# A change to a kernel

A Trainium2 kernel in raw Bass. Each change is traced through the code before it is run; then its result is given, and at the end why.

## The inputs

From the reference program:

~~~python
D_MODEL = 1024
BATCH = 1
SEQ = 256
DEPTH = 1
MEM_LEN = 256
HEAD_DIM = 128
ATTN_HEADS = 6
ATTN_KV_HEADS = 2
ATTN_GROUP = ATTN_HEADS // ATTN_KV_HEADS
WINDOW = 128
BLOCK = 128
ROPE_DIM = HEAD_DIM // 4
ROPE_THETA = 500000.0
LRU_WIDTH = 768
LRU_BLOCKS = 6
LRU_BLOCK_W = LRU_WIDTH // LRU_BLOCKS
CONV_WIDTH = 4
CONV_LEFT = CONV_WIDTH // 2
LRU_C = 8.0
MEM_HEADS = 4
N_BRANCH = 3
PEER_HEADS = 8
PEER_KEYS = 128
PEER_EXPERTS = PEER_KEYS * PEER_KEYS
PEER_QDIM = 256
PEER_HALF = PEER_QDIM // 2
PEER_TOPK = 16
PEER_CHUNK = 128
EPS = 1e-6
NEG_INF = -1e30
ATTN_Q_W = ATTN_HEADS * HEAD_DIM
ATTN_KV_W = ATTN_KV_HEADS * HEAD_DIM
MEM_Q_W = MEM_HEADS * HEAD_DIM
GATE_W = N_BRANCH * D_MODEL
IN_W = ATTN_Q_W + 2 * ATTN_KV_W + 2 * LRU_WIDTH + MEM_Q_W + GATE_W
DEPTH_2 = 2
N_MIXERS = 2
D_FF = 4 * D_MODEL
RMS_EPS = 1e-6
NEG_INF_2 = -1e30
GDN_HEADS = D_MODEL // 128
GDN_DK = 128
GDN_DV = 128
GDN_CONV = 5
GDN_CHUNK = 64
GDN_QKV = GDN_HEADS * (2 * GDN_DK + GDN_DV)
def setup_inputs(seed=0):
    out = dict(first_inputs(seed))
    for name, value in second_inputs(seed + 1).items():
        if name != "x":
            out[name + "_2"] = value
    return out
def setup_inputs(seed=0):
    import zlib
    import numpy as np
    out = dict(_drawn_inputs(seed))
    spreads = {}
    factors = {'g_mix': 2.789,
     'g_mem': 7.456,
     'gate_b': 6.191,
     'attn_sink': 64.0,
     'lru_br': 8.0,
     'lru_bi': 6.516,
     'norm_mix_2': 3.122,
     'norm_final_2': 23.495,
     'rel_bias_2': 50.368,
     'gdn_norm_w_2': 16.45,
     'g_ffn': 8.0,
     'norm_mlp_2': 8.0,
     'dswa_w_in_2': 2.858,
     'dswa_w_out_2': 2.842}
    for name, (base, spread) in spreads.items():
        noise = np.random.default_rng([zlib.crc32(name.encode()), seed]).standard_normal(out[name].shape)
        drawn = base * np.exp(spread * noise) if base else spread * noise
        out[name] = __import__('jax').numpy.asarray(drawn.astype(out[name].dtype))
    for name, factor in factors.items():
        out[name] = (out[name] * factor).astype(out[name].dtype)
    return out
~~~

## The kernel

This version passes the check below. Parts that the changes do not touch are left out, as marked.

~~~python
from contextlib import ExitStack
import numpy as np
import concourse.bass as bass
from concourse import mybir
F32 = mybir.dt.float32
I32 = mybir.dt.int32
U32 = mybir.dt.uint32
F32R = mybir.dt.float32r
ALU = mybir.AluOpType
ACT = mybir.ActivationFunctionType
AX = mybir.AxisListType
P = 128
S = 256
TT = S // P
D = 1024
KC = D // P
RING = 4
UNIT = 2048
# ... lines 19 to 27 left out
PEER_H, TOPK, KEYS = 8, 16, 128
GDN_H = 8
# ... lines 30 to 94 left out
    before = (i[:, None] <= i[None, :]).astype(np.float32)
# ... lines 96 to 113 left out
        self.sem, self.n, self.turn = sem, 0, 0
# ... lines 115 to 120 left out
        self.start, self.each, self.turn = self.n, each, i * each
    def leave(self, turns):
        assert self.n - self.start == self.each, (self.n - self.start, self.each)
        self.n, self.turn = self.start + turns * self.each, 0
# ... lines 125 to 139 left out
    def __init__(self, k, at=0):
        self.k, self.at = k, at
# ... lines 142 to 145 left out
def halves(ap):
    return ap.rearrange("p (a b) -> p a b", a=2)
# ... lines 148 to 161 left out
def stream(k, sp, until):
    until = min(until, UNITS)
    u = k.issued
    def load(slot, unit):
        sp.dma_start(k.ring[:, slot, :], k.weights[bass.ds(unit, 1), :, :].rearrange("a p n -> p (a n)"))\
          .then_inc(k.w_loaded[slot], 16)
# ... lines 168 to 186 left out
def loaded(k, pe, u, turn=0):
    pe.wait_ge(k.w_loaded[u % RING], 16 * (u // RING + 1) + turn * 16)
def slot(k, u):
    return k.ring[:, u % RING, :].rearrange("p (c n) -> p c n", c=8)
def unit_T(k, pe, u, srcT, out, turn=0):
    loaded(k, pe, u, turn)
    w = slot(k, u)
    for nb in range(2):
        for c in range(8):
            last = pe.matmul(out[:, nb * S:(nb + 1) * S], w[:, c, nb * P:(nb + 1) * P], srcT[:, c, :],
                             start=(c == 0), stop=(c == 7))
    last.then_inc(k.unit_done, 1)
def unit_N(k, pe, u, srcT, out, turn=0, first=True, final=True):
    loaded(k, pe, u, turn)
    w = slot(k, u)
    for tt in range(TT):
        for c in range(8):
            last = pe.matmul(out[tt], srcT[:, c, tt * P:(tt + 1) * P], w[:, c, :],
                             start=(first and c == 0), stop=(final and c == 7))
# ... lines 206 to 214 stand in the diff
    dve.wait_ge(k.hi_ready, turn + (u - k.whole_units + 1))
    dve.tensor_tensor(k.ring_lo[:, u % RING, :], k.ring[:, u % RING, :], plain(k.w_hi[:, u % 2, :]), ALU.subtract).then_inc(k.lo_ready, 1)
def unit_parts(k, u):
    return [ap.rearrange("p (c n) -> p c n", c=8) for ap in (k.w_hi[:, u % 2, :], k.ring_lo[:, u % RING, :])]
def split_ready(k, pe, u, n, turn=0):
# ... lines 220 to 225 left out
    for tt in range(TT):
# ... lines 227 to 233 left out
def unit_T_split(k, pe, u, h_hi, h_lo, out, turn=0):
    hi, lo = unit_parts(k, u)
    for nb in range(2):
# ... lines 237 to 243 left out
def unit_T_wide(k, pe, u, h_hi, h_both, banks, turn=0):
    hi, lo = unit_parts(k, u)
    split_ready(k, pe, u, 0, turn)
    for nb in range(2):
# ... lines 248 to 255 left out
class Seam:
# ... lines 257 to 259 left out
        self.at = 4 * n
        self.rest_at = 4 * (n - k.queries)
        self.steps = 2 * (n - k.doubles)
        at = 48 + 8 * (n % 2)
# ... lines 264 to 273 left out
    def round_hi(self, act, j):
        act.wait_ge(self.k.x_turned, self.at + j + 1)
        for c in range(2):
            n = 2 * j + c
            last = act.activation(self.k.hT_hi[:, n, :], self.k.ps[self.banks[j]][:, c * S:(c + 1) * S], ACT.Copy,
                                  scale=self.gcol[:, n:n + 1])
# ... lines 280 to 291 left out
        for tt in range(TT):
# ... lines 293 to 302 left out
    def unit(self, pe, u, out, early):
# ... lines 304 to 328 left out
        part(2, range(early, 4)).then_inc(k.unit_done, 1)
class QuerySeam(Seam):
# ... lines 331 to 337 left out
    def copy(self, act, j):
        act.wait_ge(self.k.x_turned, self.at + j + 1)
        for c in range(2):
            n = 2 * j + c
            last = act.activation(self.k.hT[:, n, :], self.k.ps[self.banks[j]][:, c * S:(c + 1) * S], ACT.Copy,
                                  scale=self.gcol[:, n:n + 1])
# ... lines 344 to 346 left out
        for tt in range(TT):
# ... lines 348 to 350 left out
class DoubleSeam(Seam):
    def __init__(self, k, gcol, banks):
# ... lines 353 to 355 left out
        self.x_sums, self.w_sums, self.mean, self.inner, self.both, self.product = (
            k.small[:, 4 * n:4 * n + 4] for n in range(6))
        self.roots, self.spare = k.small[:, 24:28], k.small[:, 28:29]
        self.one = carve(k, 8 * D, TT, P)
        (self.weighed, self.x_squared, self.w_squared, self.factor_ready, self.root_ready, self.one_ready) = (
            ctx_sem(k, "double_" + n) for n in ("weighed", "x_squared", "w_squared", "factor", "root", "one"))
    def squares(self, act, dh, tt):
        at, n = slice(dh * 512, (dh + 1) * 512), 2 * dh + tt
# ... lines 364 to 370 left out
    def factors(self, dve, own):
        raw, m, e, both = self.inner[:, 0:2], self.mean[:, 0:2], self.product[:, 0:2], self.both
# ... lines 373 to 387 left out
        dve.reciprocal(both[:, 2:4], e).then_inc(self.factor_ready, 1)
        dve.wait_ge(self.root_ready, 1)
        for tt in range(TT):
            last = dve.tensor_scalar(self.one[:, tt, :], self.k.ident, self.roots[:, 2 + tt:3 + tt], None, ALU.mult)
        last.then_inc(self.one_ready, 1)
    def take_root(self, act):
        act.wait_ge(self.factor_ready, 1)
        act.activation(self.roots, self.both, ACT.Sqrt).then_inc(self.root_ready, 1)
    def normed(self, dve):
        for tt in range(TT):
# ... lines 398 to 410 left out
class LastNorm:
# ... lines 412 to 416 left out
        self.added, self.at = k.x_added, 4 * k.seams
# ... lines 418 to 426 left out
        at = slice(half * 512, (half + 1) * 512)
# ... lines 428 to 445 left out
    def scale_right(self, act, tt):
        act.wait_ge(self.root_ready, self.steps_at + tt + 1)
        act.activation(self.k.x[:, tt, 512:D], self.w[:, tt, 512:D], ACT.Copy,
                       scale=self.root[:, tt:tt + 1]).then_inc(self.scaled, 1)
    def store(self, sp):
        for tt in range(TT):
# ... lines 452 to 455 left out
    for tt in range(TT):
# ... lines 457 to 466 left out
def ctx_sem(k, name):
    return k.stack.enter_context(k.nc.semaphore(name))
def col(k, name, n=1, at=0):
    return k.cols[:, COL[name] + at:COL[name] + at + n]
# ... lines 471 to 501 left out
def done_mark(k, pe, sem):
    pe.matmul(k.ps[7][0:1, 511:512], k.ident[:, 0:1], k.ident[:, 0:1], start=True, stop=True).then_inc(sem, 1)
# ... lines 504 to 517 left out
    m.free = lay.at
    start = 2 * FF // P * S
    at = -(-m.free // P) * P - start
# ... lines 521 to 527 left out
def projections(k):
    m, ps, U = k.mix, k.ps, FIRST
# ... lines 530 to 549 left out
    parts = [
# ... lines 551 to 560 left out
    with k.nc.Block() as block:
# ... lines 562 to 572 left out
        def _(pe):
# ... lines 574 to 605 left out
            for name, units, turned, src, _ in parts:
                for n in range(units):
                    bank = acc[use % 2]
# ... lines 609 to 625 left out
        def _(act):
# ... lines 627 to 638 left out
            def high(n):
# ... lines 640 to 642 left out
                for j in range(4):
                    act.wait_ge(k.turned, 4 * n + j + 1)
                    for i in range(2):
                        last = act.activation(dst[0][:, 2 * j + i, :], turn_ps[j][:, i * S:(i + 1) * S], ACT.Copy,
                                              scale=g[:, 2 * j + i:2 * j + i + 1])
# ... lines 648 to 654 left out
            for name, units, _, _, dst in parts:
                for n in range(units):
# ... lines 657 to 660 left out
                    act.activation(dst(n), halves(acc[use % 2][:, :]), func).then_inc(acc_out, 1)
# ... lines 662 to 669 left out
                    if use == 9:
                        act.wait_ge(lam_abs, 1)
                        act.activation(soft[1], soft[0], ACT.Exp, scale=-1.0).then_inc(lam_exp, 1)
                    use += 1
        @block.vector
        def _(dve):
            def rows(n):
                dve.wait_ge(k.squares, TT * (n + 1))
                own.up(dve.tensor_scalar(st[n][:, 2:4], st[n][:, 0:2], 1.0 / D, EPS, ALU.mult, ALU.add))
                own.settle(dve)
                dve.reciprocal(st[n][:, 4:6], st[n][:, 2:4]).then_inc(k.mean_ready, 1)
                dve.wait_ge(k.root_ready, n + 1)
                for tt in range(TT):
                    dve.tensor_scalar(scaled_rows[n][:, tt, :], opened[n][0][:, tt, :], st[n][:, 6 + tt:7 + tt], None,
                                      ALU.mult).then_inc(k.scaled, 1)
            def low(n):
# ... lines 686 to 696 left out
            def angles():
# ... lines 698 to 704 left out
                both = range(2)
# ... lines 706 to 779 left out
def attention(k):
    m, ps, U = k.mix, k.ps, FIRST
# ... lines 782 to 809 left out
    with k.nc.Block() as block:
# ... lines 811 to 884 left out
        def _(act):
# ... lines 886 to 895 left out
            def gate_tanh(n):
                act.wait_ge(k.unit_done, gate_place(n) + 1)
                for b in range(2):
                    act.activation(k.gatesT[:, 2 * n + b, :], acc[n % 2][:, b * S:(b + 1) * S], ACT.Tanh,
                                   scale=0.5, bias=k.half_b[:, 2 * n + b:2 * n + b + 1]).then_inc(gate_out, 1)
# ... lines 901 to 1069 left out
def flat(ap):
    return ap.rearrange("p h s -> p (h s)")
def merge(k, seam):
    ps, U = k.ps, FIRST
# ... lines 1074 to 1091 left out
    with k.nc.Block() as block:
# ... lines 1093 to 1096 left out
        def _(pe):
# ... lines 1098 to 1112 left out
            for nb in range(8):
# ... lines 1114 to 1118 left out
                parts = (("hi", branch_hi), ("lo", branch_hi), ("hi", lambda c: branch_lo[:, c, :]))
                def part_of(n, b):
                    lo, end = chunks[b]
                    bank = ps[2 * (nb % 2) + b // 2][:, (b % 2) * S:(b % 2 + 1) * S]
# ... lines 1123 to 1153 left out
            for n in range(1, 4):
                bank = out_bank[n]
# ... lines 1156 to 1222 left out
GROUPS = S // GROUP_T
# ... lines 1224 to 1233 left out
def peer(k, begin, seam):
    ps, U = k.ps, FIRST
    F, Q = U["peer"], U["peer_q"]
# ... lines 1237 to 1245 left out
    top = lay.take(TT, PEER_H, TOPK)
# ... lines 1247 to 1269 left out
    before = k.whole_units
# ... lines 1271 to 1274 left out
    bank = [ps[2 + g % 6] for g in range(GROUPS)]
# ... lines 1276 to 1393 left out
    def scalar(act):
# ... lines 1395 to 1399 left out
        for h in range(PEER_H + 1):
# ... lines 1401 to 1403 left out
            if h >= 1:
                act.wait_ge(score_mm, h)
                for tt in range(TT):
                    last = act.activation(sc[:, h - 1, tt].rearrange("p q k -> p (q k)"),
                                          ps[2 + (h - 1) % 2][:, tt * S:(tt + 1) * S], ACT.Copy,
                                          scale=begin.roots[:, tt:tt + 1])
# ... lines 1410 to 1429 left out
        for j in range(EARLY_R):
# ... lines 1431 to 1434 left out
            if j == 2:
                act.activation(flat(k.hT), flat(scaled), ACT.Copy).then_inc(scaled_here, 1)
# ... lines 1437 to 1439 left out
        act.activation(slotsT[:, 0:2, :], halves(ps[4][:, :]), ACT.Copy).then_inc(slots_ready, 1)
# ... lines 1441 to 1471 left out
    def vector(dve):
        low_done = [0]
        def low():
# ... lines 1475 to 1493 left out
        def factor():
# ... lines 1495 to 1506 left out
        dve.tensor_tensor(scaled, k.hT[:, :, :], over(begin.spread, KC), ALU.mult).then_inc(query_scaled, 1)
        for h in range(PEER_H):
            if h == 1:
                dve.wait_ge(k.rounded_out, k.rounds + 1)
                dve.wait_ge(k.x_saved, 16)
                dve.tensor_tensor(k.x_r[:, :], flat(scaled), plain(flat(k.hT_hi)), ALU.subtract).then_inc(h_split, 1)
# ... lines 1513 to 1530 left out
        first = top[:, :, :, 0:1].to_broadcast([P, TT, PEER_H, TOPK])
        dve.tensor_tensor(shifted, top, first, ALU.subtract).then_inc(shift_ready, 1)
# ... lines 1533 to 1539 left out
        parts = index_f.rearrange("p t (h q) a -> p t h q a", q=2)
# ... lines 1541 to 1631 left out
def gdn_layout(k):
    g = k.gdn = Kernel()
    lay = Layout(k, 0)
    H = GDN_H
    g.qkvT = lay.take(3 * H, S)
    g.zT = lay.take(H, S)
    g.A = lay.take(H, 4, P)
# ... lines 1639 to 1650 left out
    SYS = 4 * H
# ... lines 1652 to 1663 left out
    g.product = spare[:, 0:2 * P]
def gdn_project(k, seam):
    g, ps, U, H = k.gdn, k.ps, FIRST, GDN_H
# ... lines 1667 to 1684 left out
    (ab_here, ab_mm, gdn_raw, conv_ready, silu_done, square_ready, norm_mm, inv_ready, inv_root, spread_inv,
     inv_used, pick_ready, dt_abs, dt_exp, ab_act, ab_round, ab_split, cum_here, sums_mm, sums_ready, sums_exp,
     g_turned, rows_round, zeros_set, picks_made, rates_ready, inv_clear, inv_halves, first_z_out) = (ctx_sem(k, n) for n in names)
    g.scaled, g.evacuated, g.first_z_out, g.cleared = inv_used, gdn_raw, first_z_out, zeros_set
    SYS = 4 * H
# ... lines 1690 to 1696 left out
    def silu(act, n):
        act.wait_ge(conv_ready, n + 1)
        pair = flat(g.qkvT[:, 2 * n:2 * n + 2, :])
        act.activation(pair, pair, ACT.Silu).then_inc(silu_done, 1)
        if n < 8:
            act.wait_ge(silu_done, n + 1)
            if n >= 2:
                act.wait_ge(norm_mm, n - 1)
            act.activation(flat(square[:, n % 2]), pair, ACT.Square).then_inc(square_ready, 1)
# ... lines 1706 to 1715 left out
    g.silu, g.silu_done, g.conv_side, g.conv_sides = silu, silu_done, conv_side, sides
# ... lines 1717 to 1733 left out
    def tensor(pe):
# ... lines 1735 to 1773 left out
        for n in range(10):
# ... lines 1775 to 1781 left out
            if n == 7:
                pe.wait_ge(sums_ready, 1)
                pe.transpose(turned_G, g.G.rearrange("p s h -> p (s h)"), k.ident).then_inc(g_turned, 1)
# ... lines 1785 to 1792 left out
    def scalar(act):
# ... lines 1794 to 1804 left out
        for n in range(12):
# ... lines 1806 to 1809 left out
            for b in range(2):
                act.activation(g.qkvT[:, 2 * n + b, :], halves(ps[n % 2][:, :])[:, b, :], ACT.Copy,
                               scale=taps[:, middle + b:middle + b + 1])
# ... lines 1813 to 1827 left out
            if n == 3:
                act.wait_ge(ab_mm, 2)
                act.activation(th, b_of, ACT.Tanh, scale=0.5).then_inc(ab_act, 1)
            if n == 4:
                act.wait_ge(dt_abs, 1)
                act.activation(soft[1], soft[0], ACT.Exp, scale=-1.0).then_inc(dt_exp, 1)
            if n == 8:
# ... lines 1835 to 1838 left out
                for s in range(4):
                    last = act.activation(g.row_parts[0][0:SYS, s, :], turned_G, ACT.Copy,
                                          scale=g.rows_of[:, s:s + 1])
# ... lines 1842 to 1844 left out
        act.activation(g.zT[:, 0:2, :], halves(ps[0][:, :]), ACT.Copy).then_inc(first_z_out, 1)
    def vector(dve):
# ... lines 1847 to 1875 left out
        def scale(n):
# ... lines 1877 to 1937 left out
        for m in range(H):
            scale(m)
# ... lines 1940 to 1942 left out
def gdn_solve(k, seam):
    g, ps, U, H = k.gdn, k.ps, FIRST, GDN_H
    B, Q, SYS = 32, P // 2, 4 * GDN_H
    Z = U["gdn_z"]
    by_sys = lambda ap: ap.rearrange("p h s n -> p (h s) n")
    A, V, VT = by_sys(g.A), by_sys(g.V), by_sys(g.VT)
# ... lines 1949 to 1954 stand in the diff
    lay = Layout(k, g.at_A)
    v1, state = lay.take(2 * H, P), lay.take(2 * H, P)
    rhs, v2 = g.kq.rearrange("p h (d n) -> p (h d) n", d=2), carve(k, g.at_v, 2 * H, P)
    lay = Layout(k, g.at_kdec + 2 * H * S)
    o, junk = lay.take(2 * H, P), lay.take(4, P)
    gated, from_state = carve(k, g.at_kdec, H, S), carve(k, g.at_kdec, 2 * H, P)
    oT = [k.spare_r[:, n * H * S:(n + 1) * H * S].rearrange("p (h s) -> p h s", h=H) for n in range(2)]
    o_sum, o_eps, o_inv, o_root = (k.small[:, n * 16:(n + 1) * 16] for n in range(4))
    names = ("decay_mm", "decays_ready", "keys_mm", "system_built", "third_turned", "solved_set",
             "kq_mm", "kq_out", "intra_ready", "pool_done", "z_out", "natural_mm", "natural_out", "leaf_side",
             "e_mm", "e_out", "d_mm", "half_done", "placed_V", "placed_VT", "wide_mm", "wide_out", "last_mm",
             "level_done", "v1_mm", "v1_out", "state_mm", "state_out", "ks_mm", "rhs_ready", "v2_mm", "v2_out",
             "o_mm", "eps_set", "o_square", "o_roots", "o_scaled", "o_turned", "o_gated", "o_round", "o_split", "qs_mm", "qs_out")
    (decay_mm, decays_ready, keys_mm, system_built, third_turned, solved_set, kq_mm, kq_out, intra_ready,
     pool_done, z_out, natural_mm, natural_out, leaf_side, e_mm, e_out, d_mm, half_done, placed_V, placed_VT,
     wide_mm, wide_out, last_mm, level_done, v1_mm, v1_out, state_mm, state_out, ks_mm, rhs_ready, v2_mm, v2_out,
     o_mm, eps_set, o_square, o_roots, o_scaled, o_turned, o_gated, o_round, o_split,
     qs_mm, qs_out) = (ctx_sem(k, "g_" + n) for n in names)
    own = k.steps
    RI, RA, KK, NAT = (ps[1], ps[0]), ps[2:4], ps[4:6], ps[6:8]
# ... lines 1975 to 1981 stand in the diff
        return slice(b * B, (b + n) * B)
    def banked(bank, n, at=slice(None)):
        return bank[at, :].rearrange("p (s n) -> p s n", n=n)
    def group(ap, q):
        return ap[:, 4 * q:4 * q + 4, :].rearrange("p c n -> p (c n)")
    def gpsimd(pool):
        pool.wait_ge(k.unit_done, Z + 1)
        pool.tensor_tensor(k.hT[:, :, :], plain(k.hT_hi[:, :, :]), plain(k.hT_lo[:, :, :]), ALU.add).then_inc(pool_done, 1)
        pool.wait_ge(system_built, H)
        pool.memset(V[:, :, B:P], 0.0).then_inc(pool_done, 1)
    def tensor(pe):
        def keys(h):
            pe.wait_ge(g.scaled, min(6 + h, H))
            if h >= 2:
                pe.wait_ge(system_built, h - 1)
            for tt in range(TT):
# ... lines 1998 to 2007 stand in the diff
            for n, src in enumerate((g.kT, g.vT)):
                for tt in range(TT):
                    last = pe.transpose(NAT[h % 2][:, (2 * n + tt) * P:(2 * n + tt + 1) * P],
                                        src[:, h, tt * P:(tt + 1) * P], k.ident)
            last.then_inc(natural_mm, 1)
        k.whole_units += WHOLE_Z
        for h in range(H):
            if h == 0:
                pe.wait_ge(g.evacuated, H + H // 2)
            elif h == 1:
                pe.wait_ge(g.first_z_out, 1)
# ... lines 2019 to 2026 left out
            pe.matmul(RI[h % 2][:, :], g.ident_r, flat(g.far_i), start=False, stop=True).then_inc(decay_mm, 1)
            keys(h)
        pe.wait_ge(decays_ready, H)
        for h in range(H):
            for tt in range(TT):
                c = slice(tt * P, (tt + 1) * P)
                at = (h % 2) * S + tt * P
                last = pe.matmul(ps[h // 2][:, at:at + P], g.kT[:, h, c], g.qT[:, h, c], start=True, stop=True)
            if h % 2:
# ... lines 2036 to 2047 stand in the diff
                for to, of in blocks:
                    last = pe.matmul(bank[rows(to), c * B:(c + 1) * B], A[rows(of), sys, rows(to)],
# ... lines 2050 to 2056 stand in the diff
                    if to == 2 or c % 4 < 2:
                        pe.matmul(bank_t[rows(to), c * B:(c + 1) * B], sideV[rows(to), sys, :],
                                  side_E[batch][rows(to), c, :], start=True, stop=True)
            for c in range(16):
                sys = 16 * batch + c
                for to, of in blocks:
                    if to == 0 or c % 4 >= 2:
                        last = pe.matmul(bank[rows(of), c * B:(c + 1) * B], side_E[batch][rows(to), c, :],
                                         sideV[rows(to), sys, :], start=True, stop=True)
            last.then_inc(d_mm, 1)
        def level6_e(batch, bank):
            for c in range(8):
                sys, to = 8 * batch + c, slice(c % 2 * Q, c % 2 * Q + Q)
# ... lines 2070 to 2072 left out
        def level6_d(batch, bank):
            pe.wait_ge(wide_out, batch + 1)
            for c in (0, 2, 1, 3, 4, 6, 5, 7):
                sys = 8 * batch + c
                at = slice(c * Q, (c + 1) * Q)
                if c % 4 < 2:
                    last = pe.matmul(bank[0:Q, at], V[0:Q, sys, 0:Q], wide_E[batch % 2][0:Q, c, :],
                                     start=True, stop=True)
                else:
# ... lines 2082 to 2094 stand in the diff
        pe.wait_ge(half_done, 1)
        for batch in range(4):
            if batch == 2:
                pe.wait_ge(half_done, 2)
            level6_e(batch, ps[batch])
            if batch >= 1:
                level6_d(batch - 1, ps[4 + batch - 1])
        level6_d(3, ps[7])
        def products(q, bank, lhs, rhs_of, done):
# ... lines 2104 to 2127 left out
        def read_out(q):
# ... lines 2129 to 2132 left out
            for hh in range(2):
                h = 2 * q + hh
                for tt in range(TT):
                    f, s = tt, 1 - tt
                    at = slice((2 * hh + tt) * P, (2 * hh + tt + 1) * P)
                    pe.matmul(ps[4 + q][:, at], g.intraT[:, h, first_s[f], :], v1[:, 2 * h + f, :],
                              start=False, stop=False)
                    last = pe.matmul(ps[4 + q][:, at], g.intraT[:, h, second_s[s], :], v2[:, 2 * h + s, :],
                                     start=False, stop=(hh == 1 and tt == TT - 1))
            last.then_inc(o_mm, 1)
# ... lines 2143 to 2174 stand in the diff
                if tt == 0:
                    seam.turn(pe, n - 1)
            last.then_inc(k.unit_done, 1)
    def scalar(act):
        for h in range(H):
            act.wait_ge(decay_mm, h + 1)
            if h >= 2:
                act.wait_ge(system_built, h - 1)
            for s in range(2):
                act.activation(g.dA[:, h % 2, s, :], RA[h % 2][:, s * P:(s + 1) * P], ACT.Exp, scale=-1.0,
                               bias=g.G[:, s, h:h + 1])
            for s in range(4):
                last = act.activation(g.intraT[:, h, s, :], RI[h % 2][:, s * P:(s + 1) * P], ACT.Exp,
                                      bias=g.negG[:, s, h:h + 1])
# ... lines 2189 to 2194 stand in the diff
            act.activation(flat(kq[:, 2 * n:2 * n + 2, :]), ps[n][:, :], ACT.Copy).then_inc(kq_out, 1)
        def natural(h):
            act.wait_ge(natural_mm, h + 1)
            nat = NAT[h % 2]
            for tt in range(TT):
                act.activation(g.kdec[:, h, tt, :], nat[:, tt * P:(tt + 1) * P], ACT.Copy,
                               scale=g.kd[:, 3 * tt, h:h + 1])
            for t in range(2):
                act.activation(g.bv[:, h, t, :], nat[:, (2 + t) * P:(3 + t) * P], ACT.Copy,
# ... lines 2204 to 2226 stand in the diff
        def wide_copy(batch):
            act.wait_ge(wide_mm, batch + 1)
            if batch >= 2:
                act.wait_ge(last_mm, batch - 1)
            for c in range(2):
                last = act.activation(wide_E[batch % 2][0:Q, c::2, :],
# ... lines 2233 to 2239 stand in the diff
        e_copy(1, ps[1])
# ... lines 2241 to 2254 stand in the diff
                by_way = ps[bank + q][:, :].rearrange("p (h d n) -> p h d n", h=2, d=2)
                act.activation(dst[:, 4 * q:4 * q + 4:2, :], by_way[:, :, 0, :], ACT.Copy)
                for hh in range(2):
                    h = 2 * q + hh
                    last = act.activation(dst[:, 2 * h + 1, :], by_way[:, hh, 1, :], ACT.Copy,
                                          scale=g.beta[:, s, h:h + 1])
                last.then_inc(out, 1)
        solution(v1_mm, v1_out, v1, 0, first_s[1])
# ... lines 2263 to 2268 stand in the diff
            act.wait_ge(qs_mm, q + 1)
            for c in range(4):
                h, tt = 2 * q + c // 2, c % 2
                last = act.activation(from_state[:, 4 * q + c, :], ps[4 + q][:, c * P:(c + 1) * P], ACT.Copy,
                                      scale=g.eG[:, 2 - tt, h:h + 1])
            last.then_inc(qs_out, 1)
        solution(v2_mm, v2_out, v2, 0, second_s[1])
        def round_out(q):
            act.wait_ge(o_gated, q + 1)
            heads = slice(2 * q, 2 * q + 2)
            act.activation(oT[0][:, heads, :], gated[:, heads, :], ACT.Copy).then_inc(o_round, 1)
        for q in range(GROUPS):
            act.wait_ge(o_mm, q + 1)
            for c in range(4):
                act.activation(junk[:, c, :], ps[4 + q][:, c * P:(c + 1) * P], ACT.Square,
                               accum_out=o_sum[:, 4 * q + c:4 * q + c + 1]).then_inc(o_square, 1)
# ... lines 2285 to 2290 stand in the diff
        for n in range(2, 4):
            split_hi(k, act, U["gdn_out"] + n)
        seam.round_hi(act, 0)
        split_hi(k, act, U["mlp1_0"])
        seam.round_hi(act, 1)
        seam.round_hi(act, 2)
    def vector(dve):
# ... lines 2298 to 2300 left out
        for h in range(H):
# ... lines 2302 to 2308 left out
            last.then_inc(system_built, 1)
# ... lines 2310 to 2313 left out
        dve.wait_ge(system_built, H)
        own.settle(dve)
        for b in (3, 0, 1, 2):
            turned = dve.transpose(leaf[rows(b)], A[rows(b), :, rows(b)].rearrange("p s j -> p j s"))
            if b == 3:
                turned.then_inc(third_turned, 1)
            else:
# ... lines 2321 to 2346 stand in the diff
            dve.tensor_copy(V[rows(1), systems, rows(0)], banked(bank, B, rows(1)))
            dve.tensor_copy(by_head(VT[rows(0), systems, rows(1)])[:, :, 0:2, :],
                            by_head(banked(bank_t, B, rows(0)))[:, :, 0:2, :])
            dve.tensor_copy(by_head(V[rows(3), systems, rows(2)])[:, :, 2:4, :],
                            by_head(banked(bank, B, rows(3)))[:, :, 2:4, :]).then_inc(half_done, 1)
# ... lines 2352 to 2355 left out
        for batch in range(4):
            dve.wait_ge(last_mm, batch + 1)
            d = ps[4 + batch][:, :].rearrange("p (h s n) -> p h s n", h=2, s=4)
            heads = slice(2 * batch, 2 * batch + 2)
            dve.tensor_copy(g.VT[0:Q, heads, 0:2, Q:P], d[0:Q, :, 0:2, :])
            dve.tensor_copy(g.V[Q:P, heads, 2:4, 0:Q], d[Q:P, :, 2:4, :]).then_inc(level_done, 1)
        for h in range(H):
            dve.wait_ge(kq_out, h // 2 + 1)
            at = g.intraT[:, h].rearrange("p (d t) n -> p d (t n)", d=2)
            dve.tensor_tensor(at, at, kq[:, h:h + 1, :].to_broadcast([P, 2, S]), ALU.mult).then_inc(intra_ready, 1)
# ... lines 2366 to 2374 left out
                if c < 3:
                    own.up(last)
            last.then_inc(rhs_ready, 1)
# ... lines 2378 to 2385 stand in the diff
            heads = slice(2 * q, 2 * q + 2)
            dve.tensor_tensor(oT[1][:, heads, :], gated[:, heads, :], plain(oT[0][:, heads, :]), ALU.subtract)\
               .then_inc(o_split, 1)
        for q in range(GROUPS):
            at = slice(4 * q, 4 * q + 4)
# ... lines 2391 to 2421 left out
def mlp(k, layer, seam, following=None, ending=None):
    ps, F1, F2 = k.ps, FIRST[f"mlp1_{layer}"], FIRST[f"mlp2_{layer}"]
# ... lines 2424 to 2429 left out
    B = N1 * layer
# ... lines 2431 to 2438 left out
    def wide_split_hi(act, u):
# ... lines 2440 to 2442 left out
        act.activation(wide_hi[:, u % RING], slot(k, u), ACT.Copy).then_inc(k.hi_ready, 1)
# ... lines 2444 to 2452 left out
    def tensor(pe):
        def up(i, first):
            for n in range(RING):
                if not first:
                    pe.wait_ge(sum_square, i * (2 * RING) + (2 * (B + n - RING) + 1))
# ... lines 2458 to 2464 left out
        pe.wait_ge(sum_square, 2 * (B + N1 - 2) + 1)
        lo_units = k.ring_lo.rearrange("p r (c n) -> p c r n", c=8)
        hi_units = wide_hi.rearrange("p r c n -> p c r n")
        for pair in range(2):
            for q in range(4):
                u = F2 + 8 * pair + 2 * q
                at = slice(0, RING, 3) if u % RING == RING - 1 else slice(u % RING, u % RING + 2)
                parts = ((mid_hi, hi_units), (mid_lo, hi_units), (mid_hi, lo_units))
                def product(n, tt):
# ... lines 2474 to 2479 left out
                if q < 3:
                    for n in range(3):
                        split_ready(k, pe, u + 1, n)
                        if pair == 0 and n == 0:
                            pe.wait_ge(mid_ready, B + 4 * (q + 1))
                        for tt in range(TT):
                            last = product(n, tt)
                else:
                    if pair == 0:
                        pe.wait_ge(mid_ready, B + 4 * (q + 1))
# ... lines 2490 to 2500 left out
    def scalar(act):
        def turn(i, first, last=False):
            for n in range(RING):
# ... lines 2504 to 2510 left out
                if not (first and n < 2):
                    act.wait_ge(mid_ready, i * RING + (B + n - 1))
                if first and n == 0:
                    act.activation(flat(mid[:, 0]), ps[0][:, :], ACT.Copy).then_inc(lows_out, 1)
# ... lines 2515 to 2518 left out
                act.wait_ge(sum_square, i * (2 * RING) + 2 * (B + n + 1))
# ... lines 2520 to 2543 left out
    def vector(dve):
# ... lines 2545 to 2548 left out
        def turn(i, first=False, last=False):
            for n in range(RING):
                if last and n == 3:
                    wide_split_lo(dve, F2 + 1)
                dve.wait_ge(lows_out, i * RING + (B + n + 1))
# ... lines 2554 to 2556 left out
                else:
# ... lines 2558 to 2560 left out
                    dve.wait_ge(sum_square, i * (2 * RING) + 2 * (B + n) + 1)
# ... lines 2562 to 2568 left out
                dve.wait_ge(mid_round, i * RING + (B + n + 1))
                at = bass.ds(i * (2 * RING) + 2 * n, 2)
                dve.tensor_tensor(mid_lo[:, at, :], m, plain(mid_hi[:, at, :]), ALU.subtract).then_inc(mid_ready, 1)
        turn(0, first=True)
# ... lines 2573 to 2602 left out
    for tt in range(TT):
        src = bass.AP(k.bias_dram.tensor, j * DELTAS + tt * P, [[1, P], [DS_PER * DELTAS, G], [1, S]])
        pool.dma_start(k.ds.bias[:, j % 2, :, tt * S:(tt + 1) * S], src).then_inc(here, 16)
def ds_layer(k, seam, following):
    ps, F, O = k.ps, FIRST["ds_in"], FIRST["ds_out"]
# ... lines 2608 to 2640 left out
    def tensor(pe):
        def unit(n):
            bank = ps[n % 2]
# ... lines 2644 to 2662 left out
        def turn(j, groups=range(G)):
# ... lines 2664 to 2732 left out
        def first_out(m):
            split_ready(k, pe, O, m)
            pe.wait_ge((o_round, o_split, o_round)[m], 8)
# ... lines 2736 to 2746 left out
        pe.wait_ge(o_round, 2 * J)
# ... lines 2748 to 2773 left out
    def scalar(act):
        def evacuate(n):
            act.wait_ge(k.unit_done, F + n + 1)
            v = V_UNITS[n - 9]
            for tt in range(TT):
                last = act.activation(d.v[:, tt, v * S:(v + 1) * S], ps[n % 2][:, tt * S:(tt + 1) * S], ACT.Copy,
                                      scale=seam.root[:, tt:tt + 1])
# ... lines 2781 to 2797 left out
        def round_out(j):
            rows, c = out_rows(j), j // 2
            act.wait_ge(pv, j + 1)
            act.activation(d.oT[0][rows, c:c + 4:3, :], halves(ps[6][rows, :]), ACT.Copy).then_inc(o_round, 1)
            act.activation(d.oT[0][rows, c + 6, :], ps[7][rows, 0:S], ACT.Copy).then_inc(o_round, 1)
# ... lines 2803 to 2848 left out
    def vector(dve):
# ... lines 2850 to 2876 left out
        def split_out(j):
            rows, c = out_rows(j), j // 2
            for n, (at, src) in enumerate(((slice(c, c + 4, 3), halves(ps[6][rows, :])),
                                           (slice(c + 6, c + 7), ps[7][rows, 0:S].rearrange("p (a s) -> p a s", a=1)))):
                dve.wait_ge(o_round, 2 * j + n + 1)
# ... lines 2882 to 2900 left out
        for tt in range(TT):
# ... lines 2902 to 3007 left out
def build(nc, args, out):
# ... lines 3009 to 3014 left out
    with ExitStack() as stack:
        k.stack = stack
        def sb(name, shape, dt=F32):
            return stack.enter_context(nc.sbuf_tensor("s_" + name, shape, dt))
        with ExitStack() as first:
            def low(name, *dims):
                return first.enter_context(nc.sbuf_tensor("s_" + name, [P, *dims], F32R))
# ... lines 3022 to 3029 left out
        k.hT = sb("hT", [P, KC, S])
# ... lines 3031 to 3035 left out
        k.rows = sb("rows", [P, NROWS])
# ... lines 3037 to 3040 left out
        k.slots = sb("slots", [P, 3, S])
        k.ps = [stack.enter_context(nc.psum_tensor(f"bank{n}", [P, 512], F32)) for n in range(8)]
        k.ident = k.consts[:, CON["ident"]:CON["ident"] + P]
# ... lines 3044 to 3047 left out
        k.unit_done = ctx_sem(k, "unit_done")
# ... lines 3049 to 3062 left out
def program(k):
    mixer_layout(k)
    high = Layout(k, k.ARENA - 2 * UNIT - TT * D - 2 * S)
# ... lines 3066 to 3079 left out
def lay_out(i):
    w_in = i["w_in"][0]
    at = np.cumsum([0, HEADS * P, KV_HEADS * P, KV_HEADS * P, 768, 768, MEM_HEADS * P, 3 * D])
# ... lines 3083 to 3115 left out
    parts = {
# ... lines 3117 to 3124 left out
    rows = np.concatenate([i["attn_sink"][0], i["gdn_a_log_2"][0].ravel(), i["gdn_dt_bias_2"][0].ravel()])
# ... lines 3126 to 3146 left out
~~~

## The check

Each version is built for the chip and then run in the instruction-level simulator with its race detector on. The run must end, and the outputs must be finite and agree with the reference within bounds. A version can fail by a data race, a semaphore race, a deadlock, NaN or inf, wrong values, a read of memory that it has not written, or a refusal by the build. The simulator fills memory that was never written with NaN and refuses most reads of bytes that still belong to an earlier tile. The race detector takes semaphore waits and drains, with what follows from them, as order. Queue order serves between TensorE's matmuls and transposes, except in the row-tile case below; on another engine it does not order a compute instruction's write after an earlier compute instruction's read, whatever the distance. It also counts as data races, when nothing orders them, two engines on one PSUM bank and 32-partition quadrant, reads included; two matmuls from different row tiles of one tiling mode into one bank and quadrant; and two Pool instructions in which different Q7 cores both read or both write the same 16 partitions, the cores being counted from each operand's start partition. A wait on an engine's compute instruction covers its earlier compute instructions. Most reads of SBUF or PSUM bytes last written under another tensor's name are refused, padding included.

## Change 1, to the kernel above

~~~diff
--- before.py
+++ after.py
@@ -206,9 +206,11 @@
     last.then_inc(k.unit_done, 1)
 def plain(ap):
     return ap.bitcast(F32)
-def split_hi(k, act, u, turn=0, ring_turn=0):
+def split_hi(k, act, u, turn=0, ring_turn=0, free=None):
     act.wait_ge(k.w_loaded[u % RING], 16 * (u // RING + 1) + ring_turn * 16)
-    if u >= 2:
+    if free is not None:
+        act.wait_ge(k.unit_done, free)
+    elif u >= 2:
         act.wait_ge(k.unit_done, turn + (u - 1))
     act.activation(k.w_hi[:, u % 2, :], k.ring[:, u % RING, :], ACT.Copy).then_inc(k.hi_ready, 1)
 def split_lo(k, dve, u, turn=0):
@@ -1949,6 +1951,11 @@
     SIDES = len(g.conv_sides)
     sideV, sideVT = V[:, :, 0:B], VT[:, :, 3 * B:4 * B]
     leaf, one, solved = V[:, :, 0:B], g.one, A[:, :, 3 * B:4 * B]
+    HB = B // 2
+    leaf_E = third_low = flat(k.slots[:, 1:3, :]).rearrange("p (s n) -> p s n", n=HB)
+    turn_bank = (ps[1], ps[2], ps[3], ps[1])
+    def both(ap):
+        return bass.AP(ap.tensor, ap.offset, [list(ap.ap[0]), [HB * (P + 1), 2], *(list(d) for d in ap.ap[1:])])
     kq = g.kq
     side_E = [carve(k, g.at_v + n * 16 * B, 16, B) for n in range(2)]
     wide_E = [carve(k, g.at_v + 32 * B + n * 8 * Q, 8, Q) for n in range(2)]
@@ -1975,7 +1982,6 @@
     blocks = [(0, 1), (2, 3)]
     GROUPS = H // 2
     first_s, second_s = (0, 3), (1, 2)
-    z_heads = (None, (0, 1, 2), (3, 4, 5), (6, 7))
     members = [[(2 * q + hh, d) for hh in range(2) for d in range(2)] for q in range(GROUPS)]
     system = (lambda h, s: g.VT[:, h, s, :] if s < 2 else g.V[:, h, s, :])
     def rows(b, n=1):
@@ -1998,10 +2004,14 @@
                 c = slice(tt * P, (tt + 1) * P)
                 last = pe.matmul(KK[h % 2][:, c], g.kT[:, h, c], g.kT[:, h, c], start=True, stop=True)
             last.then_inc(keys_mm, 1)
-        def z_unit(n):
-            if n == 3:
-                pe.wait_ge(z_out, 1)
-            unit_T(k, pe, Z + n, k.hT, ps[4 + n % 2])
+        def z_half(n, nb, out):
+            loaded(k, pe, Z + n)
+            w = slot(k, Z + n)
+            for c in range(8):
+                last = pe.matmul(out[:, nb * S:(nb + 1) * S], w[:, c, nb * P:(nb + 1) * P], k.hT[:, c, :],
+                                 start=(c == 0), stop=(c == 7))
+            if nb == 1:
+                last.then_inc(k.unit_done, 1)
         def natural(h):
             if h >= 2:
                 pe.wait_ge(natural_out, h - 1)
@@ -2036,12 +2046,39 @@
                 last.then_inc(kq_mm, 1)
         pe.wait_ge(system_built, H)
         pe.wait_ge(pool_done, 1)
-        for n in range(1, 4):
-            z_unit(n)
-            for h in z_heads[n]:
-                if h == 4:
-                    pe.wait_ge(g.silu_done, 12)
-                natural(h)
+        for nb in range(2):
+            z_half(1, nb, ps[5])
+        natural(0)
+        natural(1)
+        z_half(2, 0, ps[4])
+        natural(2)
+        natural(3)
+        z_half(2, 1, ps[4])
+        pe.wait_ge(g.silu_done, 12)
+        natural(4)
+        natural(5)
+        def leaf_e(bank):
+            pe.wait_ge(kq_out, 4)
+            pe.wait_ge(leaf_side, 1)
+            for sys in range(SYS):
+                for b in range(4):
+                    low = A[rows(b), sys, b * B:b * B + HB] if b < 3 else third_low[rows(3), sys, :]
+                    last = pe.matmul(bank[b * B:b * B + HB, sys * HB:(sys + 1) * HB], low, sideVT[rows(b), sys, HB:B],
+                                     start=True, stop=True)
+            last.then_inc(e_mm, 1)
+        def leaf_d(bank):
+            pe.wait_ge(e_out, 1)
+            pe.wait_ge(leaf_side, 2)
+            for sys in range(SYS):
+                for b in range(4):
+                    top = slice(b * B, b * B + HB)
+                    last = pe.matmul(bank[rows(b), sys * HB:(sys + 1) * HB], sideV[top, sys, :], leaf_E[top, sys, :],
+                                     start=True, stop=True)
+            last.then_inc(d_mm, 1)
+        leaf_e(ps[2])
+        natural(6)
+        natural(7)
+        leaf_d(ps[3])
         def level5_e(batch, bank):
             for c in range(16):
                 sys = 16 * batch + c
@@ -2050,7 +2087,7 @@
                                      sideVT[rows(of), sys, :], start=True, stop=True)
             last.then_inc(e_mm, 1)
         def level5_d(batch, bank_t, bank):
-            pe.wait_ge(e_out, batch + 1)
+            pe.wait_ge(e_out, batch + 2)
             for c in range(16):
                 sys = 16 * batch + c
                 for to, of in blocks:
@@ -2082,13 +2119,12 @@
                     last = pe.matmul(bank[Q:P, at], wide_E[batch % 2][0:Q, c, :], V[0:Q, sys, 0:Q],
                                      start=True, stop=True)
             last.then_inc(last_mm, 1)
-        pe.wait_ge(kq_out, 4)
-        pe.wait_ge(leaf_side, 1)
+        pe.wait_ge(leaf_side, 4)
         level5_e(0, ps[0])
         level5_e(1, ps[1])
-        pe.wait_ge(z_out, 3)
+        pe.wait_ge(z_out, 2)
         pe.wait_ge(natural_out, H)
-        pe.wait_ge(leaf_side, 2)
+        pe.wait_ge(leaf_side, 5)
         level5_d(0, ps[4], ps[5])
         level5_d(1, ps[6], ps[7])
         pe.wait_ge(placed_VT, 1)
@@ -2143,32 +2179,42 @@
         def turn(q):
             pe.wait_ge(o_scaled, q + 1)
             for c in range(4):
-                last = pe.transpose(ps[q][:, c * P:(c + 1) * P], o[:, 4 * q + c, :], k.ident)
+                last = pe.transpose(turn_bank[q][:, c * P:(c + 1) * P], o[:, 4 * q + c, :], k.ident)
             last.then_inc(o_turned, 1)
         out_bank = lambda n, tt: ps[(4 + 2 * n + tt) % 8][:, 0:S]
-        def out_of(n, tt, parts, heads):
+        def out_of(n, tt, parts, heads, first=(0, 0), final=(2, H - 1)):
             hi, lo = unit_parts(k, U["gdn_out"] + n)
             for m in parts:
                 split_ready(k, pe, U["gdn_out"] + n, m)
                 for h in heads:
                     last = pe.matmul(out_bank(n, tt), oT[m == 1][:, h, tt * P:(tt + 1) * P], (hi, hi, lo)[m][:, h, :],
-                                     start=(m == 0 and h == 0), stop=(m == 2 and h == H - 1))
+                                     start=((m, h) == first), stop=((m, h) == final))
             return last
         for q in range(GROUPS):
             read_out(q)
             if q >= 1:
                 turn(q - 1)
+            if q < 2:
+                z_half(3, q, ps[0])
+        early = lambda tt, parts, heads: out_of(0, tt, parts, heads, final=(1, H - 1))
         pe.wait_ge(o_round, 2)
         for tt in range(TT):
-            out_of(0, tt, (0,), range(4))
+            early(tt, (0,), range(4))
+        pe.wait_ge(o_gated, 1)
         turn(3)
+        pe.wait_ge(o_round, 3)
+        for tt in range(TT):
+            early(tt, (0,), range(4, 6))
+        for tt in range(TT):
+            early(tt, (2,), range(6))
         pe.wait_ge(o_round, 4)
         for tt in range(TT):
-            out_of(0, tt, (0,), range(4, H))
+            early(tt, (0, 2), range(6, H))
         pe.wait_ge(o_split, 4)
         for tt in range(TT):
-            last = out_of(0, tt, (1, 2), range(H))
+            last = early(tt, (1,), range(H))
         last.then_inc(k.unit_done, 1)
+        pe.wait_ge(z_out, 3)
         for n in range(1, 4):
             for tt in range(TT):
                 last = out_of(n, tt, (0, 1, 2), range(H))
@@ -2189,6 +2235,7 @@
             last.then_inc(decays_ready, 1)
         k.whole_units += WHOLE_Z
         act.wait_ge(third_turned, 1)
+        act.activation(third_low[rows(3)], A[rows(3), :, 3 * B:3 * B + HB], ACT.Copy).then_inc(solved_set, 1)
         act.activation(solved, one, ACT.Copy).then_inc(solved_set, 1)
         for n in range(4):
             act.wait_ge(kq_mm, n + 1)
@@ -2204,23 +2251,30 @@
                                scale=g.beta[:, t, h:h + 1])
             act.activation(g.bv[:, h, 2:4, :], halves(nat[:, 2 * P:4 * P]), ACT.Copy).then_inc(natural_out, 1)
         act.activation(o_root[:, 0:1], k.ident[:, 0:1], ACT.Silu)
-        for n in range(1, 4):
+        def gate_out(n, bank):
             act.wait_ge(k.unit_done, Z + n + 1)
-            act.activation(g.zT[:, 2 * n:2 * n + 2, :], halves(ps[4 + n % 2][:, :]), ACT.Silu).then_inc(z_out, 1)
-            for h in z_heads[n]:
-                natural(h)
-            if n == 2:
-                split_hi(k, act, Z + 4)
-            if n == 1:
-                g.silu(act, 10)
-                g.silu(act, 11)
-                act.wait_ge(g.first_z_out, 1)
-                act.activation(g.zT[:, 0:2, :], g.zT[:, 0:2, :], ACT.Silu)
+            act.activation(g.zT[:, 2 * n:2 * n + 2, :], halves(bank[:, :]), ACT.Silu).then_inc(z_out, 1)
+        gate_out(1, ps[5])
+        natural(0)
+        natural(1)
+        g.silu(act, 10)
+        g.silu(act, 11)
+        natural(2)
+        natural(3)
+        act.wait_ge(g.first_z_out, 1)
+        act.activation(g.zT[:, 0:2, :], g.zT[:, 0:2, :], ACT.Silu)
+        gate_out(2, ps[4])
+        natural(4)
+        natural(5)
+        act.wait_ge(e_mm, 1)
+        act.activation(leaf_E, ps[2][:, :].rearrange("p (s n) -> p s n", n=HB), ACT.Copy, scale=-1.0).then_inc(e_out, 1)
+        natural(6)
+        natural(7)
         def place(dst, side, b, first=0, n=4):
             view = lambda ap: ap.rearrange("p (h s) n -> p h s n", s=4)[:, :, first:first + n, :]
             return act.activation(view(dst[rows(b), :, rows(b)]), view(side[rows(b)]), ACT.Copy)
         def e_copy(batch, bank):
-            act.wait_ge(e_mm, batch + 1)
+            act.wait_ge(e_mm, batch + 2)
             for to, _ in blocks:
                 last = act.activation(side_E[batch][rows(to)], banked(bank, B, rows(to)), ACT.Copy, scale=-1.0)
             last.then_inc(e_out, 1)
@@ -2233,7 +2287,7 @@
                                       ps[batch][c * Q:(c + 1) * Q, 0:4 * Q].rearrange("p (s n) -> p s n", n=Q),
                                       ACT.Copy, scale=-1.0)
             last.then_inc(wide_out, 1)
-        act.wait_ge(leaf_side, 1)
+        act.wait_ge(leaf_side, 4)
         act.wait_ge(g.cleared, 2)
         e_copy(0, ps[0])
         place(VT, sideVT, 2).then_inc(placed_VT, 1)
@@ -2241,14 +2295,14 @@
         place(VT, sideVT, 0, 0, 2)
         place(VT, sideVT, 1, 0, 2).then_inc(placed_VT, 1)
         wide_copy(0)
-        act.wait_ge(leaf_side, 2)
+        act.wait_ge(leaf_side, 5)
         act.wait_ge(pool_done, 2)
         place(V, sideV, 2, 2, 2)
         wide_copy(1)
         place(V, sideV, 3, 2, 2).then_inc(placed_V, 1)
         wide_copy(2)
         wide_copy(3)
-        split_hi(k, act, Z + 5)
+        split_hi(k, act, Z + 4, free=Z + 1)
         def solution(mm, out, dst, bank, s):
             for q in range(GROUPS):
                 act.wait_ge(mm, q + 1)
@@ -2263,6 +2317,7 @@
         for q in range(GROUPS):
             act.wait_ge(state_mm, q + 1)
             act.activation(group(state, q), ps[4 + q][:, :], ACT.Copy).then_inc(state_out, 1)
+        split_hi(k, act, Z + 5, free=Z + 1)
         act.wait_ge(eps_set, 1)
         act.activation(o_root[:, 0:1], k.ident[:, 0:1], ACT.Sqrt)
         for q in range(GROUPS):
@@ -2285,6 +2340,8 @@
             act.wait_ge(o_square, 4 * (q + 1))
             act.activation(o_root[:, 4 * q:4 * q + 4], o_sum[:, 4 * q:4 * q + 4], ACT.Sqrt, scale=1.0 / P,
                            bias=o_eps[:, 0:1]).then_inc(o_roots, 1)
+            if q == 3:
+                gate_out(3, ps[0])
             if q >= 1:
                 round_out(q - 1)
         round_out(3)
@@ -2321,26 +2378,35 @@
                 own.up(turned)
         dve.wait_ge(third_turned, 1)
         own.settle(dve)
-        dve.wait_ge(solved_set, 1)
-        for j in range(B - 1):
-            n = B - 1 - j
-            out = g.product[:, 0:n * (j + 1)].rearrange("p (a b) -> p a b", a=n)
-            factor = leaf[:, j, j + 1:B].rearrange("p (a b) -> p a b", b=1).to_broadcast([P, n, j + 1])
-            row = solved[:, j, 0:j + 1].rearrange("p (a b) -> p a b", a=1).to_broadcast([P, n, j + 1])
-            below = solved[:, j + 1:B, 0:j + 1]
+        dve.wait_ge(solved_set, 2)
+        for j in range(HB - 1):
+            n = HB - 1 - j
+            out = g.product[:, 0:2 * n * (j + 1)].rearrange("p (h a b) -> p h a b", h=2, a=n)
+            factor = both(leaf[:, j, j + 1:HB].rearrange("p (a b) -> p a b", b=1).to_broadcast([P, n, j + 1]))
+            row = both(solved[:, j, 0:j + 1].rearrange("p (a b) -> p a b", a=1).to_broadcast([P, n, j + 1]))
+            below = both(solved[:, j + 1:HB, 0:j + 1])
             own.up(dve.tensor_tensor(out, factor, row, ALU.mult))
             own.settle(dve)
             own.up(dve.tensor_tensor(below, below, out, ALU.subtract))
             own.settle(dve)
-        dve.transpose(sideVT.rearrange("p s i -> p i s"), solved).then_inc(leaf_side, 1)
+        def side_rows(at):
+            return dve.transpose(sideVT[:, :, at].rearrange("p s i -> p i s"), solved[:, at, :])
+        low, high = slice(0, HB), slice(HB, B)
+        side_rows(high).then_inc(leaf_side, 1)
         dve.transpose(sideV.rearrange("p s c -> p c s"), solved.rearrange("p i c -> p c i")).then_inc(leaf_side, 1)
-        dve.wait_ge(leaf_side, 2)
+        side_rows(low).then_inc(leaf_side, 1)
+        dve.wait_ge(d_mm, 1)
+        dve.tensor_tensor(sideVT[:, :, high], sideVT[:, :, high], ps[3][:, :].rearrange("p (s n) -> p s n", n=HB),
+                          ALU.add).then_inc(leaf_side, 1)
+        dve.wait_ge(leaf_side, 4)
+        dve.transpose(sideV, sideVT).then_inc(leaf_side, 1)
+        dve.wait_ge(leaf_side, 5)
         dve.wait_ge(pool_done, 2)
         own.up(dve.tensor_copy(V[rows(1), :, rows(1)], sideV[rows(1)]))
         dve.wait_ge(placed_VT, 1)
         own.settle(dve)
         def update(batch, bank_t, bank):
-            dve.wait_ge(d_mm, batch + 1)
+            dve.wait_ge(d_mm, batch + 2)
             systems = slice(16 * batch, 16 * batch + 16)
             by_head = lambda ap: ap.rearrange("p (h s) n -> p h s n", s=4)
             dve.tensor_copy(VT[rows(2), systems, rows(3)], banked(bank_t, B, rows(2)))
@@ -2378,8 +2444,10 @@
         split_lo(k, dve, U["gdn_out"] + 1)
         def gate(q):
             dve.wait_ge(o_turned, q + 1)
+            if q == 3:
+                dve.wait_ge(z_out, 3)
             heads = slice(2 * q, 2 * q + 2)
-            dve.scalar_tensor_tensor(out=flat(gated[:, heads, :]), in0=ps[q][:, :], scalar=col(k, "gdn_norm"),
+            dve.scalar_tensor_tensor(out=flat(gated[:, heads, :]), in0=turn_bank[q][:, :], scalar=col(k, "gdn_norm"),
                                      in1=flat(g.zT[:, heads, :]), op0=ALU.mult, op1=ALU.mult).then_inc(o_gated, 1)
         def split_out(q):
             dve.wait_ge(o_round, q + 1)
~~~

### Trace

1. Hunks in order.
   - `split_hi` gains `free`, an alternative `unit_done` threshold.
   - New names in `gdn_solve`: `HB` = 16, `leaf_E = third_low` over `k.slots[:, 1:3, :]`, `turn_bank` (ps1, ps2, ps3, ps1) and `both`.
   - `z_heads` goes; `z_unit` becomes `z_half`.
   - PE: z units 1 and 2 interleaved with `natural`; new `leaf_e` (ps2) and `leaf_d` (ps3); level5 counts shift by one on `e_mm`/`e_out`; `leaf_side` thresholds become 4 and 5, `z_out` 2.
   - PE read-out: z unit 3 in ps0, turns in `turn_bank`, gdn_out unit 0 reordered.
   - ACT: new copy to `third_low`, `gate_out`, the `leaf_E` copy, moved `split_hi` calls, and `gate_out(3, ps[0])`.
   - DVE: elimination in 16-row halves, split transposes, a PSUM add, shifted `d_mm`, and `gate` on `turn_bank`.

2. `both`, shapes. `leaf` is V[:, :, 0:32] and `solved` is A[:, :, 96:128], both with row pitch 128. The step `HB * (P + 1)` = 2064 elements moves 16 rows and 16 columns, which is the second diagonal half. At j = 0, n = 15 and `out` takes 2·15·1 = 30 elements; at j = 7, 2·8·8 = 128; at j = 14, 2·1·15 = 30. `g.product` has 256. Operands have three free dims, which fits the three 3-D patterns the Trainium skill gives for the two-tensor layout. All steps stay inside a partition row.

3. Algebra of the merge. `leaf[s, j, i]` holds A[i, s, j], so each half solves to T_a or T_b. `side_rows` gives sideVT[c, s, i] = T[i, c]. `leaf_e` contracts 32 partitions of `low` with `sideVT[rows(b), sys, HB:B]`, giving (T_b L)[i', j] for the 16 low columns. The copy scales by -1.0. `leaf_d` contracts 16 partitions of `sideV[top]`, giving -(T_b L T_a)[i', c], which is added to columns 16..31 of `sideVT`. The signs and places are right.

4. Do the leaf matmuls break the row-tile rule? In `leaf_e` block b reads rows 32b and writes partitions 32b..32b+15; in `leaf_d` rows 32b give partitions 32b..32b+31. Different row tiles land in different quadrants. Each bank takes 32·16 = 512 fp32, one 2 KiB bank. `pe.wait_ge(kq_out, 4)` frees ps2 and ps3. No clash.

5. `leaf_side` sequence on DVE: 1 (high transpose), 2 (sideV), 3 (low), 4 (add), 5 (re-transpose). `leaf_e` needs 1, `leaf_d` needs 2, and level5 needs 4 for `sideVT` and 5 for `sideV`. The add waits `d_mm` 1, which follows PE's reads of `sideVT` and `sideV`. `dve.wait_ge(leaf_side, 4)` stands before the last transpose. One engine does all the increments, so no threshold is ambiguous.

6. `e_mm`, `e_out`, `d_mm` after the shift: the leaf takes 1 and level5 batches 0 and 1 take 2 and 3. `e_copy(batch)` waits batch + 2, `level5_d` waits batch + 2, `update` waits batch + 2. Consistent.

7. `third_low`: why it exists and who orders it. `solved` overlays A[:, :, 96:128], so block 3's original low half must be saved first. The lines are:
   `act.wait_ge(third_turned, 1)`
   `act.activation(third_low[rows(3)], A[rows(3), :, 3 * B:3 * B + HB], ACT.Copy).then_inc(solved_set, 1)`
   `act.activation(solved, one, ACT.Copy).then_inc(solved_set, 1)`
   The first reads partitions 96..127, columns 96..111 of all 32 systems. The second writes partitions 0..127, columns 96..127 of the same systems. The overlap is 32 partitions × 32 systems × 16 columns.

8. Is anything between that read and that write? The wait on `third_turned` is ahead of both and concerns DVE's transpose. No `act.wait_ge(solved_set, 1)` stands between the two activations, and no drain. The first's increment is awaited only by DVE, as `dve.wait_ge(solved_set, 2)`, after the write. ScalarE's queue is FIFO by the Trainium skill's SBUF/PSUM pages, but FIFO issue is not the completion of an earlier read, and the check states that on an engine other than TensorE queue order does not order a compute instruction's write after an earlier compute instruction's read, whatever the distance. The pair is unordered on every run. By contrast the overwrite of `third_low` by `leaf_E` is ordered: `act.wait_ge(e_mm, 1)` follows PE's last read.

9. Could the accesses avoid the detector by naming different bytes? `solved` is built from `A[:, :, 3 * B:4 * B]` with the same `A`, and the read begins at the same column 96. They are the same bytes of `g.A`. The suspicion stands.

10. Remaining places. `z_half(3, q, ps[0])` follows `read_out(q)`, whose waits are partly left out; gdn_out unit 2 reuses ps0 behind `pe.wait_ge(z_out, 3)`. `turn(3)` reuses ps1 behind `o_gated` 1. `gate(3)` waits `z_out` 3, and ACT reaches `gate_out(3)` before `round_out(2)`; PE has finished unit 3 by its q = 1 trip, so no cycle appears. `split_hi(..., free=Z + 1)` writes a `w_hi` half whose earlier users are split units before the whole z units, so unit Z's completion covers them. Other users of `k.slots` in this phase are in left-out lines.

11. Weighing. The merge arithmetic, counts and banks hold. The one certain fault is on ScalarE: a read of A's block 3 followed directly by a write over the same bytes, with no wait. It lies early in `gdn_solve`, before the later rearrangements, and does not depend on the schedule. Values would probably come out right in queue order, so the forecast is that the race detector reports it.

Verdict before the run: it fails with a data race (chance of passing: 7 in 100).

### Result

The version failed with a data race.

~~~text
RaceCondition: Single-core race (core 0)
WRITE(s_arena) without proper synchronization with prior op READ(s_arena) which is Activation instruction #712, but this WRITE is only synchronized with Activation instructions through #711.
Prior Instruction I-13547 : ACT Activation wait:S[g_third_turned]>=1 out=[dt.float32@s_slots_set+73984:[[768, 32], [1, 512]]] in=[dt.float32@s_arena_set+3547232:[[36864, 32], [128, 32], [1, 16]], 0, 1, 0] func=ActivationFunctionType.Copy  update:S[g_solved_set]++1
Current Instruction I-13548 : ACT Activation out=[dt.float32@s_arena_set+8288:[[36864, 128], [128, 32], [1, 32]]] in=[dt.float32@s_arena_set+28768:[[36864, 128], [128, 32], [1, 32]], 0, 1, 0] func=ActivationFunctionType.Copy  update:S[g_solved_set]++1
~~~

## Trying a fix

Steps 7 and 8 found this: I-13547 is the `third_low` read of `s_arena`, Activation #712, and I-13548 the `solved` write, synchronized only through #711. The repair must order that write after #712, which the first `solved_set` increment signals.

~~~diff
--- before.py
+++ after.py
@@ -2237,4 +2237,5 @@
         act.wait_ge(third_turned, 1)
         act.activation(third_low[rows(3)], A[rows(3), :, 3 * B:3 * B + HB], ACT.Copy).then_inc(solved_set, 1)
+        act.wait_ge(solved_set, 1)
         act.activation(solved, one, ACT.Copy).then_inc(solved_set, 1)
         for n in range(4):
~~~

ScalarE now waits for its own first `solved_set` increment, so the read of block 3 is complete before `solved` is written. The second increment is ordered after that wait, and DVE still waits for 2, so no count changes and no cycle arises. The leaf merge's remaining counts and banks hold as recounted. The risk is a second fault behind this one, in the reordered z units, `k.slots` or the moved `split_hi` calls, where left-out lines decide. Chance of passing: 73 in 100.

The patched version passed the check.

The run confirms that the added wait closes the reported race and that the check finds nothing further; the patched version was not run on a chip. `act.wait_ge(solved_set, 1)` cures the fault at its place and keeps all of change 1. It gives up only the overlap of the two ScalarE copies. The leaf merge, the counts and the moved `split_hi` calls passed together, and no run tested one of them alone.

## Why change 1 failed

The deciding rule comes from the check: on an engine other than TensorE, queue order does not order a compute instruction's write after an earlier compute instruction's read.

Before change 1 a single copy over `solved` stood there, with no ScalarE read of those bytes beside it. The wait on `third_turned` ordered that copy after DVE's transpose of block 3.

Harm on a chip is unclear. The Trainium skill's PSUM page calls the ScalarE queue strict FIFO, and its ScalarE page has back-to-back ACTIVATEs overlap by about 93 ns, which does not settle whether the write can overtake the read.

The trace in hindsight. Step 8 decided it, with the overlap counted in step 7.

One false detail stands in step 8, where the FIFO queue is credited to the "SBUF/PSUM pages". The SBUF page does not call the ScalarE queue FIFO; the PSUM page and the TensorE page do.

The recounted figures hold: 2064, 30, 128 and 30 in step 2, and 512 columns in step 4.

Step 10 leaned on left-out lines for `read_out`, the earlier `w_hi` users and `k.slots`. Since the patched version passes with every line of change 1 kept, the check accepts those, the leaf merge and the shifted counts. The trace named no second fault.

To carry over. When a change adds a read of bytes that the same engine overwrites later, and the engine is not TensorE, look between the two for a drain or a wait that covers the read. That wait may be on the read's own increment, on that of a later compute instruction of the engine, or on something that follows from either. A wait that both instructions share, placed ahead of the read, does not order them for this check.
